# A change to a kernel

A Trainium2 kernel in raw Bass. Each change is traced through the code before it is run; then its result is given, and at the end why.

## The inputs

From the reference program:

~~~python
D_MODEL = 1024
BATCH = 1
SEQ = 512
DEPTH = 2
GRID_W = 64
CTX_LEN = 256
HEAD_DIM = 64
ATTN_DIM = D_MODEL // 2
N_Q_HEADS = ATTN_DIM // HEAD_DIM
N_KV_HEADS = N_Q_HEADS // 4
Q_PER_KV = N_Q_HEADS // N_KV_HEADS
KV_DIM = N_KV_HEADS * HEAD_DIM
GMLP_DIM = D_MODEL - ATTN_DIM
GMLP_GROUP_DIM = 128
N_GMLP_GROUPS = GMLP_DIM // GMLP_GROUP_DIM
CHUNK = 128
MIX_DIM = ATTN_DIM + GMLP_DIM
IN_DIM = ATTN_DIM + 2 * KV_DIM + 2 * GMLP_DIM
FF_DIM = 4 * D_MODEL
Q_BLOCK = 128
ROPE_THETA = 10000.0
EPS = 1e-6
N_MOD = 6
D_MIX = 1024
MLA_HEADS = 6
MLA_Q_RANK = 256
MLA_KV_RANK = 128
MLA_NOPE = 64
MLA_ROPE = 32
MLA_V = 64
POOL_WINDOWS = (2, 4, 8, 16)
POOL_GROUP = 64
POOL_WIDTH = POOL_GROUP * len(POOL_WINDOWS)
FOX_HEADS = 6
FOX_HEAD_DIM = 64
FOX_GATE_BIAS_INIT = 2.0
BLOCK_Q = 128
D_FF = 2816
IN_Q_A = MLA_Q_RANK
IN_KV_A = MLA_KV_RANK
IN_K_ROPE = MLA_ROPE
IN_POOL = POOL_WIDTH
IN_FOX_QKV = 3 * FOX_HEADS * FOX_HEAD_DIM
IN_FOX_F = FOX_HEADS
_drawn_inputs = setup_inputs
def setup_inputs(seed=0):
    out = dict(first_inputs(seed))
    for name, value in second_inputs(seed + 1).items():
        if name != "x":
            out[name + "_2"] = value
    return out
def setup_inputs(seed=0):
    import zlib
    import numpy as np
    out = dict(_drawn_inputs(seed))
    spreads = {}
    factors = {'ctx': 3.222,
     'norm1_g': 4.04,
     'q_norm_g': 8.0,
     'k_norm_g': 8.0,
     'gmlp_norm_g': 6.942,
     'b_spatial': 7.113,
     'norm2_g': 2.79,
     'ffn1_norm_2': 8.0,
     'mix_norm_2': 7.382,
     'q_a_norm_2': 8.0,
     'kv_a_norm_2': 21.626,
     'pool_scale_2': 8.0,
     'ffn2_norm_2': 8.0,
     'final_norm_2': 7.877}
    for name, (base, spread) in spreads.items():
        noise = np.random.default_rng([zlib.crc32(name.encode()), seed]).standard_normal(out[name].shape)
        drawn = base * np.exp(spread * noise) if base else spread * noise
        out[name] = __import__('jax').numpy.asarray(drawn.astype(out[name].dtype))
    for name, factor in factors.items():
        out[name] = (out[name] * factor).astype(out[name].dtype)
    return out
~~~

## The kernel

This version passes the check below. Parts that the changes do not touch are left out, as marked.

~~~python
import math
import numpy as np
import concourse.bass as bass
from concourse import mybir
F32 = mybir.dt.float32
F32R = mybir.dt.float32r
ALU = mybir.AluOpType
ACT = mybir.ActivationFunctionType
AX = mybir.AxisListType
P = 128
D = 1024
KD = D // P
# ... lines 13 to 79 left out
def build_program(nc, a, out):
    from contextlib import ExitStack
    ctx = ExitStack()
    with ctx:
# ... lines 84 to 164 left out
        names = ("w_hi w_lo chunk_done z_taken gate_taken up_taken silu_ready relu_ready t_ready mid_hi mid_lo r_taken "
                 "sq_done sq_part sq_last rs_col rs_diag rs_cast sumsq sum_ready root_ready rstd_ready norm_t h_hi h_lo "
                 "warm_zero mod_used mod_taken mod_turned mod_added fd_free macc msum madd ws_turned ws_copied g_turned g_var g_root g_rs g_hat g_mixed gm_t gm_hi gm_lo "
                 "k_ms k_root k_rs k_n q_ms q_root q_rs q_rot q_fin k_his k_los q_his q_los v_turned v_copied "
                 "s_ready s_max p_exp p_inv p_norm p_turned pt_act pt_dve pv_done ao_hi ao_lo "
                 "mla_sq mla_ms mla_root mla_n mla_q mla_qc mla_kr mla_qf mla_k mla_kc mla_v mla_vc "
                 "fox_vt fox_vc fox_a fox_e fox_c c_hi c_lo c_rows sel_done o_zero r_const bd_zero pool_s pool_m pool_y pool_t pool_hi pool_lo "
# ... lines 172 to 182 left out
        for n in ("z_taken", "r_taken", "t_ready", "relu_ready", "mid_lo"):
            totals[n] = 2
        totals["gate_taken"] = totals["up_taken"] = totals["silu_ready"] = totals["h_lo"] = 1
        class Stage:
            def __init__(self, kind, counts, chunks=0, **spec):
                self.kind, self.spec = kind, spec
                self.chunk0 = sum(s.chunks for s in stages)
                self.chunks = chunks
                self.base = dict(totals)
                for n, k in counts.items():
                    totals[n] += k
                stages.append(self)
            def __getattr__(self, n):
                return self.spec[n]
            def at(self, name, k):
                return self.base[name] + k
        def add_norm(sets, a_col, b_col, to_h=True, block2=False):
            compact = to_h and any(s.chunks for s in stages)
            n = 1 if compact else len(sets)
            counts = dict(rs_col=1, rs_diag=sum(W[s] // P for s in sets), rs_cast=len(sets)) if compact else dict(rstd_ready=n)
            Stage("norm", dict(counts, sum_ready=1, root_ready=n, norm_t=KD * len(sets), h_hi=KD * len(sets),
                               h_lo=KD * len(sets)), sets=sets, a_col=a_col, b_col=b_col, to_h=to_h, block2=block2, compact=compact)
        def col(r):
            return lambda s, m: pc[:, r + m:r + m + 1]
        def no_shift(s, m):
            return zero_col[:, 0:1]
        Stage("setup", {})
        Stage("mod", {})
        for l in range(L):
            both = ("lat", "ctx")
            more = both if l < L - 1 else ("lat",)
            def a_col(i, l=l):
                return lambda s, m: gains[:, l, i, 0 if s == "lat" else 1, m:m + 1]
            def b_col(i, l=l):
                return lambda s, m: modv[:, l, 24 * i + m, (0 if s == "lat" else 1):(1 if s == "lat" else 2)]
            def gate(i, l=l):
                return lambda s, m: modv[:, l, bass.ds(24 * i + 16 + m, 1), 0 if s == "lat" else 1]
            add_norm(both, a_col(0), b_col(0))
            Stage("linear_z", dict(z_taken=14, ws_turned=1, ws_copied=1, g_turned=2, g_var=2, g_root=2, g_rs=2, g_hat=2, g_mixed=2,
                                   gm_t=4, ws_loaded=80, k_ms=1, k_root=1, k_rs=1, k_n=2, q_ms=2, q_root=2, q_rs=2, q_rot=5, q_fin=5,
                                   k_his=4, k_los=4, q_his=2, q_los=2, v_turned=1, v_copied=1), 14, w="w_in", l=l, sets=both, more=more)
            heads_qk = stages[-1]
            ahead = None
            for s in more[::-1]:
                nq = W[s] // P
                keys = C + T if s == "lat" else C
                U = 8 * nq
                groups = U * (2 if keys > BANK else 1)
                n_prep = 6 if s == "lat" else 8
                Stage("attention", dict(s_ready=U, s_max=U, p_exp=U, p_inv=U, p_norm=U, p_turned=groups, q_his=n_prep, q_los=n_prep,
                                        pt_act=groups // 2, pt_dve=groups // 2, pv_done=U // 2,
                                        ao_hi=4, ao_lo=4, gm_hi=4 * len(more) * (s == "lat"), gm_lo=4 * len(more) * (s == "lat")),
                      first=True, s=s, l=l, nq=nq, heads=8, qk=heads_qk, ahead=ahead, leads=s != "lat", last_keys=s == more[-1],
                      gm=[(s2, g) for s2 in more for g in range(4)] if s == "lat" else [])
                ahead = stages[-1]
            Stage("linear_r", dict(r_taken=8, sumsq=1, sq_part=1, sq_last=len(more)), 8, src="w_out", l=l, sets=more, gate=gate(0), group=None,
                  final=True, kt=KD, prep=None, block2=False)
            add_norm(more, a_col(1), b_col(1))
            for g in range(FF1_GROUPS):
                Stage("linear_sqrelu", dict(relu_ready=8, t_ready=8, mid_hi=8, mid_lo=8), 8, l=l, sets=more, group=g)
                last = g == FF1_GROUPS - 1
                ends = last and l == L - 1
                split_sq = len(more) * (last and not ends)
                Stage("linear_r", dict(r_taken=8, sumsq=1 * last, norm_t=8 * ends, h_hi=8 * ends, h_lo=8 * ends,
                                       sq_part=int(split_sq > 0), sq_last=split_sq), 8,
                      src="w_ff2", l=l, sets=more, gate=gate(1), group=g, final=last, kt=KD,
                      prep=(R_F1, hh_lat, hl_lat) if ends else None, block2=ends)
        lat = ("lat",)
        for l in range(L):
            def half(s, m):
                return 0.5
            def one(s, m):
                return 1.0
            for part in ("ffn1", "mix", "ffn2"):
                if part == "mix":
                    Stage("linear_z2", dict(z_taken=16, sum_ready=1, root_ready=1, rstd_ready=1), 16, l=l, sets=lat)
                    z2 = stages[-1]
                    Stage("mixer2", dict(bd_zero=1, c_hi=1, q_his=4, q_los=4, pool_s=1, pool_m=2, pool_y=2, pool_t=2, pool_hi=2, pool_lo=2, fox_vt=3,
                                         fox_vc=3, fox_a=1, fox_e=2, fox_c=1, mla_sq=3, mla_ms=2, mla_root=2, mla_n=3, mla_q=6,
                                         mla_qc=6, mla_kr=1, mla_qf=6, mla_k=3, mla_kc=12, mla_v=4, mla_vc=4, rf_loaded=48,
                                         mla_loaded=128, bd_loaded=64), l=l)
                    mixer = z2.spec["mixer"] = stages[-1]
                    U = 12 * TT
                    Stage("attention", dict(s_ready=U, s_max=U, p_exp=U, p_inv=U, p_norm=U, p_turned=U, q_his=20, q_los=20, sel_done=6, o_zero=4, c_rows=4, c_lo=4, pt_act=U,
                                            pv_done=U // 2, ao_hi=6, ao_lo=6),
                          first=False, s="lat", l=l, nq=TT, heads=12, mixer=mixer, z2=z2, ahead=None, leads=False)
                    att = stages[-1]
                    Stage("linear_r", dict(r_taken=8, sumsq=1, norm_t=8, h_hi=8, h_lo=8), 8, src="w_out_2", l=l, sets=lat,
                          gate=one, group=None, final=True, kt=KD, prep=(R_F2 + KD * l, h2h, h2l), block2=True, attention=att)
                else:
                    for g in range(F2_GROUPS):
                        n1 = int(g == 0)
                        Stage("linear_glu", dict(gate_taken=FG, up_taken=FG, silu_ready=FG, t_ready=FG, mid_hi=FG, mid_lo=FG,
                                                 sum_ready=n1, root_ready=n1, rstd_ready=n1), 2 * FG, l=l, sets=lat,
                              group=g, part=part, x=(h2h, h2l) if part == "ffn2" else (hh_lat, hl_lat))
                        last = g == F2_GROUPS - 1
                        if part == "ffn1":
                            prep = (R_MX + KD * l, hh_lat, hl_lat)
                        else:
                            prep = (R_F1 + KD * (l + 1), hh_lat, hl_lat) if l < L - 1 else None
                        k = 8 * (last and prep is not None)
                        tail = last and prep is None
                        Stage("linear_r", dict(r_taken=8, sumsq=1 * last, norm_t=k, h_hi=k, h_lo=k, sq_part=1 * tail,
                                               sq_last=1 * tail, y_ready=8 * tail, y_turned=1 * tail), 8,
                              src=part + "_w_down_2", l=l, sets=lat, gate=half, group=g, final=last, kt=FG,
                              prep=prep if last else None, block2=True, tail=tail)
        Stage("finish", dict(sum_ready=1, root_ready=1, rs_col=1, y_turned=1, y_copied=TT, y_scaled=TT))
        linear = [s for s in stages if s.chunks]
        n_chunks = sum(s.chunks for s in stages)
        def kt_of(st):
            return st.spec.get("kt", KD)
        def next_kt(st):
            i = linear.index(st)
            return kt_of(linear[i + 1]) if i + 1 < len(linear) else None
        def chunk_pairs(eng, st, body):
            n = st.chunks // 2
            if n > 1:
                with eng.Fori(0, n - 1) as i:
                    body(i * 2, kt_of(st))
            body(st.chunks - 2, next_kt(st))
        MB = 512
        feed_blocks, feed_pieces, feed_of, feed_ends, feed_right = [], [], {}, {}, {}
        def feed(st, blocks, per_chunk):
            first = len(feed_pieces)
            feed_ends[id(st)] = range(len(feed_blocks), len(feed_blocks) + len(blocks))
            for l, b in blocks:
                for k0 in range(0, KD, 2):
                    feed_pieces.append((len(feed_blocks), k0))
                feed_right[len(feed_blocks)] = st.kind == "linear_sqrelu"
                feed_blocks.append((l, b))
            for c, n in enumerate(per_chunk):
                feed_of[id(st), c] = range(first, first + n)
                first += n
            assert first == len(feed_pieces)
        later = [(1, b) for b in range(12)]
        for st in stages:
            if st.kind == "linear_z" and st.l == 0:
                feed(st, [(0, 4), (0, 5), (0, 6), (0, 7)], [2 if c in (3, 5, 7, 9) else 1 for c in range(12)])
            elif st.kind == "linear_r" and st.src == "w_out" and st.l == 0:
                feed(st, [(0, 8), (0, 9)], [1] * 8)
            elif st.kind == "linear_sqrelu" and st.l == 0 and st.group == 0:
                feed(st, [(0, 10), (0, 11)], [1] * 8)
            elif st.kind in ("linear_sqrelu", "linear_r") and st.l == 0 and later and st.spec.get("src", "w_ff2") == "w_ff2":
                feed(st, [later.pop(0), later.pop(0)], [1] * 8)
        assert not later and len(feed_blocks) == 20
        def feeds(st):
            return id(st) in feed_ends
        def conds_of(l, b):
            return 2 if l == 0 or b < 4 else 1
        def turned_sums(n):
            return n >= 6
        def sum_bank(n, c):
            first, second = ((0, 4), (1, 5)) if feed_right[n] else ((2, 6), (3, 7))
            if conds_of(*feed_blocks[n]) == 1:
                return first[n % 2]
            return (first, second)[n % 2][c]
        def feed_piece(n):
            a0 = 1024 * (n % 3)
            home = scr[:, 2048 + a0:3072 + a0] if feed_pieces[n][0] < 4 else z[:, 5120 + a0:6144 + a0]
            return home.rearrange("p (k m) -> p k m", k=2)
        def feed_acc(n, c):
            if n < 4:
                a0 = 10240 + 1024 * (n % 2) + MB * c
                return scr[:, a0:a0 + MB]
            a0 = 8192 + 1024 * (n % 2) + MB * c
            return z[:, a0:a0 + MB]
        def tile_ds(i):
# ... lines 350 to 376 left out
            return bank(b)[:, 0:8 * nt].rearrange("p (t h) -> p t h", h=8)[:, :, 2 * i0:2 * i1]
        def q_scales(sets, i0, i1):
            nt = TT + CT * ("ctx" in sets)
            return rq[:, 0:nt, 2 * i0:2 * i1]
        def q_scale(st, u):
            hd, qt = unit(st, u)
            t = qt + (TT if st.s == "ctx" else 0)
            return rq[:, t, hd:hd + 1]
        k_all = scr[:, 5120:5888]
        v_all = scr[:, 6656:7424].rearrange("p (t f) -> p t f", t=6)
        wq_b = scr[:, 0:1536].rearrange("p (k h m) -> p k h m", k=2, h=MLA_H)
        wkv_b = scr[:, 11392:12160].rearrange("p (a h f) -> p a h f", a=2, h=MLA_H)
        mla_kt = [scr[:, 1920 + 512 * i:2432 + 512 * i] for i in range(6)]
        mla_qt = [scr[:, 4992 + 512 * i:5504 + 512 * i] for i in range(6)]
        mla_sq = [scr[:, 8064 + 512 * i:8576 + 512 * i] for i in range(3)]
        mla_rs = [scr[:, 9600 + 512 * i:10112 + 512 * i] for i in range(2)]
        mla_tb = z[:, 10240:10752]
        pool_bd = scr[:, 11136:11392].rearrange("p (j m) -> p j m", j=2)
        ctx_hi, ctx_lo = ctx_scr[:, 0:2048], ctx_scr[:, 2048:4096]
        pool_a = ctx_lo[:, 0:1024].rearrange("p (j t) -> p j t", j=2)
        pool_b = ctx_lo[:, 1024:2048].rearrange("p (j t) -> p j t", j=2)
        fox_t = [ctx_hi[0:FOX_H, 512 * i:512 * i + 512] for i in range(4)]
        v_mla = z[:, 16 * T:16 * T + 4 * 384].rearrange("p (t f) -> p t f", t=4)
        x_free = x_ctx[:].rearrange("p k t -> p (k t)")
        def att_p(st, u, n):
            if st.first:
                p0 = (7424, 8192, 3584, 4352)[u % 4]
                return scr[:, p0:p0 + n]
            return (scr[:, 8064:8576], scr[:, 8576:9088], x_free[:, 512:1024], x_free[:, 1024:1536], x_free[:, 1536:2048])[u % 5][:, 0:n]
        def att_pt(st, u, c0, c1):
            p0 = (8960 + 768 * (u % 4)) if st.first else 9088 + 512 * (u % 4)
            return scr[:, p0 + c0:p0 + c1]
        norm_rs = {"lat": scr[:, 0:512], "ctx": scr[:, 512:768]}
        rs_diag = {"lat": scr[:, 0:512], "ctx": scr[:, 512:768]}
        sq_late = {"lat": z[:, 1536:2048], "ctx": z[:, 3584:3840]}
        norm_tmp = [scr[:, 768 + 512 * i:1280 + 512 * i] for i in range(2)]
        sq_tmp = {"lat": z[:, 0:512], "ctx": z[:, 512:768]}
        sq_sum = {"lat": z[:, 768:1280], "ctx": z[:, 1280:1536]}
        rstd2, sq_sum2 = x_free[:, 0:512], x_free[:, 512:1024]
        prep_tmp = [x_free[:, 1024:1536], x_free[:, 1536:2048]]
        glu_t, glu_silu, glu_gate, glu_up, sq_tmp2 = [z[:, 8192 + 512 * i:8704 + 512 * i] for i in range(5)]
        ff_t = {"lat": [z[:, 2048:2560], z[:, 2560:3072]], "ctx": [z[:, 3072:3328], z[:, 3328:3584]]}
        ff_r = {"lat": [z[:, 3584:4096], z[:, 4096:4608]], "ctx": [z[:, 4608:4864], z[:, 4864:5120]]}
        def splits_sum(st):
            return st.final and (not st.block2 or tail(st))
        def tail(st):
            return st.spec.get("tail", False)
        def y_tile(m):
            return z[:, 512 * m:512 * m + 512]
        def y_bank(t, half):
            return ((0, 1, 4, 5), (6, 7, 2, 3))[half][t]
        Y_SUMS = 384
        def late_square(st, s):
            return glu_up if st.block2 else sq_late[s]
        def running_sum(st, s):
            return sq_sum2 if st.block2 else sq_sum[s]
        def rs_cols(sets):
            return rs_col[:, 0:sum(W[s] // P for s in sets)]
        def rs_home(st, s):
            if not st.compact:
                return norm_rs[s]
            return bank({"lat": 2, "ctx": 6}[s], W[s])
        def n_keys(st, qt):
            if st.first:
                return C + T if st.s == "lat" else C
            return (qt + 1) * P
        def key_groups(st, qt):
            n = n_keys(st, qt) // P
            return [range(0, min(4, n))] + ([range(4, n)] if n > 4 else [])
        def unit(st, u):
            pair, r = divmod(u, 2 * st.nq)
            return 2 * pair + r % 2, r // 2
        def pair_ends(st, u):
            return u % (2 * st.nq) == 2 * st.nq - 1
        def pair_bank(st, pair):
            return bank(6 + pair % 2, st.nq * P)
        def all_groups(st):
            found = []
            for u in range(st.heads * st.nq):
                for kts in key_groups(st, unit(st, u)[1]):
# ... lines 457 to 463 stand in the diff
            return st.heads * st.nq
        def steps(st, more):
            return range(units_of(st) + (0 if st.leads else more))
        def older(st, u, back):
            if u >= back:
                return (st, u - back) if u - back < units_of(st) else (None, 0)
            before = st.ahead
            if before and u - back + units_of(before) >= 0:
                return before, u - back + units_of(before)
            return None, 0
        def lag(st):
            return 3 if st.first else 4
        def s_slot(st, u, n):
            if st.first:
                b = 2 * (u % 2)
            else:
                b = 2 + u % 2 if u < S_WIDE else u % 4
            return ps[:, b * BANK:b * BANK + n]
        def s_depth(st, u):
            return 2 if st.first or u < S_WIDE else 4
        def prepares(st, u):
            pair, r = divmod(u, 2 * st.nq)
            at = ((1, 3) if st.nq > 2 else (0, 2)) if st.first or pair > 1 else (3, 5)
            if r not in at:
                return None
            hd = 2 * pair + 2 + at.index(r)
            if st.first:
                if hd < st.heads:
                    return st.s, hd
                return ("lat", hd - st.heads) if st.s == "ctx" else None
            return hd if hd < st.heads else None
        def low_behind(st):
            return 2 if st.nq > 2 else 1
        def q_rows(s, hd):
            r = 64 * (hd % 2)
            q = q_hl[hd % 4]
            return zt(hd // 2, s)[r:r + 64, :], q[r:r + 64, 0:W[s]], q[64 - r:128 - r, 0:W[s]]
        def scr_tile(a0):
            return scr_r[:, a0:a0 + T]
        def split2(hd):
            if hd < MLA_H:
                qh, kh = ((h2h[:, 6, :], h2h[:, 7, :]), (h2l[:, 1, :], h2l[:, 2, :]),
                          (hl_ctx[:, 0:2, :], hl_ctx[:, 2:4, :]), (hl_ctx[:, 4:6, :], hl_ctx[:, 6:8, :]),
                          (hh_ctx[:, 0:2, :], hh_ctx[:, 2:4, :]), (hh_ctx[:, 4:6, :], hh_ctx[:, 6:8, :]))[hd]
                if hd >= 2:
                    qh, kh = (x.rearrange("p k t -> p (k t)") for x in (qh, kh))
                return [qh, scr_tile(4992 + T * hd), kh, scr_tile(1920 + T * hd)]
            f = hd - MLA_H
            if f % 4 == 1:
                return [scr_tile(T * j) for j in range(3)] + [scr_tile(11136)]
            if f % 4 == 3:
                return [scr_tile(1920 + T * j) for j in range(4)]
            t = (hl_ctx if f % 4 == 0 else hh_ctx)[:].rearrange("p k t -> p (k t)")
            return [t[:, T * j:T * j + T] for j in range(4)]
        def split2_of(hd):
            qh, ql, kh, kl = split2(hd)
            if hd < MLA_H:
                own, q, k = slice(0, MLA_D), mla_qt[hd], mla_kt[hd]
            else:
                f = hd - MLA_H
                own, q, k = slice(64 * (f % 2), 64 * (f % 2) + 64), zt(5 + f // 2), zt(8 + f // 2)
            return [(q[own], qh[own], ql[own]), (k[own], kh[own], kl[own])]
        def bias_rows(hd):
            o = 64 - 64 * ((hd - MLA_H) % 2)
            return o, [t[o:o + 64] for t in split2(hd)]
        def k_part(s):
            return k_all[:, C:C + T] if s == "lat" else k_all[:, 0:C]
        Z2_TILES = (2, 0, 1, 14, 3, 4, 11, 12, 13, 5, 8, 6, 9, 7, 10)
        Z2_AHEAD = 10
        PART = 6
        S_WIDE = 32
        def chunk_of(u):
            return Z2_AHEAD + u // PART
        def chunk_ends(u):
            c = chunk_of(u) - 1
            return c if u and u % PART == 0 and c < len(Z2_TILES) else None
        def next_split(u):
            if u < 0:
                return None
            c = 16 if u == S_WIDE - 1 else chunk_ends(u) and chunk_ends(u) + 1
# ... lines 544 to 565 left out
        def mixed_tile(st, k):
            if st.block2 and k < 2:
                return out_home(st.attention, k)
            return hh_lat[:, k, :], hl_lat[:, k, :]
        with nc.Block() as block:
            @block.sync
            def _(sp):
# ... lines 573 to 585 left out
                def load_pieces(st, c):
                    for n in feed_of.get((id(st), c), ()):
# ... lines 588 to 591 left out
                        if n == 16:
                            ctx_att = [s for s in stages if s.kind == "attention"][0]
                            sp.wait_ge(S["q_los"], ctx_att.at("q_los", 8))
# ... lines 595 to 703 left out
            def _(pe):
# ... lines 705 to 828 left out
                def beside_units(st, u):
# ... lines 830 to 870 left out
                    if u == S_WIDE - 2:
# ... lines 872 to 887 left out
                for st in stages:
# ... lines 889 to 1134 left out
                                    wl = w_lo_sb[:, c, k * P:(k + 1) * P]
                                    hi, lo = mixed_tile(st, k)
                                    nc.tensor.matmul(dst, wl, hi, start=(k == order[0]), stop=False)
                                    nc.tensor.matmul(dst, wh, lo, start=False, stop=False)
                                    mm = nc.tensor.matmul(dst, wh, hi, start=False, stop=(k == order[7]))
                                if "ctx" in st.sets:
                                    mm = products(bank(down_banks["ctx"] + c, C), c, KD, hh_ctx, hl_ctx, C)
                                mm.then_inc(S["chunk_done"], 1)
                            if st.block2:
                                run_mixed(st, taken)
                            else:
                                run_linear(st, taken, down_banks, h, splits=[(2, st.chunks, st.sets)])
                        elif tail(st):
                            run_linear(st, taken, down_banks, mid2, inputs="mid_lo", splits=[(0, 2, st.sets)])
                            for c in (2, 4, 6):
                                run_linear(st, taken, down_banks, mid2, splits=[(c, c + 2, st.sets)])
                                if c == 4:
                                    turn_y(st, range(4), range(TT))
                            turn_y(st, (4, 5), (0, 1))
                            pe.wait_ge(S["r_taken"], st.at("r_taken", 7))
                            turn_y(st, (4, 5), (2,))
                            turn_y(st, (6,), (0, 1, 2))
                            pe.wait_ge(S["r_taken"], st.at("r_taken", 8))
                            turn_y(st, (4, 5, 6), (3,))
                            turn_y(st, (7,), (0, 1, 2)).then_inc(S["y_turned"], 1)
                        else:
                            run_linear(st, taken, down_banks, mid1 if st.src == "w_ff2" else mid2, inputs="mid_lo")
                        sums_of(st, (2, 6), "r_taken")
                    elif st.kind == "attention":
                        if st.first:
                            pe.wait_ge(S["z_taken"], st.at("z_taken", 0))
                            pe.wait_ge(S["gm_t"], st.at("gm_t", 0))
                            pe.wait_ge(S["v_copied"], st.at("v_copied", 0))
                        else:
                            pe.wait_ge(S["r_const"], 4)
                            pe.wait_ge(S["mla_vc"], st.mixer.at("mla_vc", 4))
                        U = st.heads * st.nq
                        def scores(u):
                            hd, qt = unit(st, u)
                            n = n_keys(st, qt)
                            if st.at("p_exp", u + 1 - s_depth(st, u)) > 0:
                                pe.wait_ge(S["p_exp"], st.at("p_exp", u + 1 - s_depth(st, u)))
                            if not st.first and u in (S_WIDE, S_WIDE + 1):
                                pe.wait_ge(S["z_taken"], st.z2.at("z_taken", len(Z2_TILES)))
                            dst = s_slot(st, u, n)
                            if st.first and u == 1:
                                pe.wait_ge(S["q_root"], st.at("q_root", -1))
                                if st.l == 0:
                                    pe.wait_ge(S["madd"], 5)
                            if st.first:
                                if qt == 0:
                                    pe.wait_ge(S["q_los"], st.at("q_los", hd - 1))
                                    pe.wait_ge(S["k_los"], st.qk.at("k_los", 2 + 2 * (hd // 4)))
                                q = q_hl[hd % 4][:, qt * P:(qt + 1) * P]
                                for c0 in range(0, n, BANK):
                                    c1 = min(n, c0 + BANK)
                                    nc.tensor.matmul(dst[:, c0:c1], q, k_hi[:, hd // 4, c0:c1], start=True, stop=False)
                                    mm = nc.tensor.matmul(dst[:, c0:c1], q, k_lo[hd // 4][:, c0:c1], start=False, stop=True)
                            else:
                                if qt == 0:
                                    pe.wait_ge(S["q_los"], st.at("q_los", 2 * hd - 2))
                                    if hd >= MLA_H:
                                        f = hd - MLA_H
                                        pe.wait_ge(S["sel_done"], st.at("sel_done", f + 1))
                                        if f < 4:
                                            pe.wait_ge(S["c_rows"], st.at("c_rows", f + 1))
                                            pe.wait_ge(S["c_lo"], st.at("c_lo", f + 1))
                                r1 = MLA_D if hd < MLA_H else P
                                qh, ql, kh, kl = split2(hd)
                                t0, t1 = qt * P, (qt + 1) * P
                                nc.tensor.matmul(dst, ql[0:r1, t0:t1], kh[0:r1, 0:n], start=True, stop=False)
                                nc.tensor.matmul(dst, qh[0:r1, t0:t1], kl[0:r1, 0:n], start=False, stop=False)
                                nc.tensor.matmul(dst, qh[0:r1, t0:t1], kh[0:r1, 0:n], start=False, stop=False)
                                mm = nc.tensor.matmul(dst[:, n - P:n], ident_r[:], mask_r[:], start=False, stop=True)
                            mm.then_inc(S["s_ready"], 1)
                        def turn_p(st, v):
                            groups = all_groups(st)
                            pe.wait_ge(S["p_norm"], st.at("p_norm", v + 1))
                            p = att_p(st, v, n_keys(st, unit(st, v)[1]))
                            for i, (w, kts) in enumerate(groups):
# ... lines 1215 to 1221 stand in the diff
                                    mm = nc.tensor.transpose(bank(4 + i % 2)[:, j * P:(j + 1) * P], p[:, kt * P:(kt + 1) * P],
                                                             ident)
                                mm.then_inc(S["p_turned"], 1)
                        def values(st, v):
                            groups = all_groups(st)
                            hd, qt = unit(st, v)
                            pair = hd // 2
                            done = sum(w <= v for w, _ in groups)
                            for act in (True, False):
                                n = "pt_act" if act else "pt_dve"
                                if copies(st, done, act):
                                    pe.wait_ge(S[n], st.at(n, copies(st, done, act)))
                            if st.first and pair == 0 and qt == 0:
                                pe.wait_ge(S["q_fin"], st.at("q_fin", 0))
                                pe.wait_ge(S["q_root"], st.at("q_root", 0))
                            if not st.first and qt == 0 and pair < 2:
                                pe.wait_ge(S["mla_qc"], st.mixer.at("mla_qc", 3 + pair))
                                pe.wait_ge(S["mla_qf"], st.mixer.at("mla_qf", 3 + pair))
                            if not st.first and v == 2 * st.nq * (MLA_H // 2) + 1:
                                pe.wait_ge(S["fox_vc"], st.mixer.at("fox_vc", 3))
                            if qt == 0 and st.at("ao_lo", pair - 1) > 0:
                                pe.wait_ge(S["ao_lo"], st.at("ao_lo", pair - 1))
                            nk = n_keys(st, qt) // P
                            for kt in range(nk):
                                for r in range(2):
                                    if st.first:
                                        val = v_all[:, kt, 64 * (hd // 4):64 * (hd // 4) + 64]
                                    elif hd < MLA_H:
                                        val = v_mla[:, kt, P * pair + 64 * r:P * pair + 64 * r + 64]
                                    else:
                                        c0 = kt * P + 64 * r
                                        val = zt(11 + (hd - MLA_H) // 2)[:, c0:c0 + 64]
                                    mm = nc.tensor.matmul(pair_bank(st, pair)[64 * r:64 * r + 64, qt * P:(qt + 1) * P], val,
                                                          att_pt(st, v - 1 + r, kt * P, (kt + 1) * P), start=(kt == 0),
                                                          stop=(kt == nk - 1))
                            mm.then_inc(S["pv_done"], 1)
                        for u in steps(st, lag(st) + 2):
                            if u < U:
                                scores(u)
                                if not st.first:
                                    beside_units(st, u)
                            old, v = older(st, u, lag(st))
                            if old:
                                turn_p(old, v)
                            old, v = older(st, u, lag(st) + 2)
                            if old and v % 2:
                                values(old, v)
                    elif st.kind == "finish":
                        pe.wait_ge(S["sumsq"], st.at("sumsq", 0))
                        for t in range(TT):
                            mm = nc.tensor.matmul(bank(y_bank(3, 1))[:, Y_SUMS + t:Y_SUMS + t + 1], sq_sum2[:, t * P:(t + 1) * P],
                                                  konst[:, K_AVG_D:K_AVG_D + 1], start=True, stop=True)
                        mm.then_inc(S["sum_ready"], 1)
                        pe.wait_ge(S["root_ready"], st.at("root_ready", 1))
                        turn_y(stages[-2], (7,), (3,)).then_inc(S["y_turned"], 1)
            @block.scalar
            def _(act):
                def split(g, slot, kt, width=None):
                    if kt is None:
                        return
                    width = width or kt * P
                    if not isinstance(g, int) or g >= 2:
                        act.wait_ge(S["chunk_done"], g - 1)
                    turn = turns(g, slot)
                    act.wait_ge(w_loaded[slot], turn)
                    nc.scalar.activation(w_hi_sb[:, slot, 0:width], w_raw[:, slot, 0:width], ACT.Copy
                                         ).then_inc(S["w_hi"], 1)
                def turns(g, slot):
                    return (g + (2 - slot)) * 8
                def root(dst, src):
                    return nc.scalar.activation(dst, src, ACT.Sqrt, bias=eps_col[:, 0:1])
                def deferred_root(st):
                    use_table(ACT.Sqrt)
                    act.wait_ge(S["sum_ready"], st.at("sum_ready", 1))
                    root(rstd2, bank(4)).then_inc(S["root_ready"], 1)
                table_cols = iter(range(32))
                def use_table(func):
                    c = next(table_cols)
                    nc.scalar.activation(table_out[:, c:c + 1], zero_col[:], func)
                def hi_copy(dst, src, bias=None):
# ... lines 1302 to 1304 left out
                def prepare(qk, s, hd):
# ... lines 1306 to 1310 left out
                    hi_copy(hi, q).then_inc(S["q_his"], 1)
# ... lines 1312 to 1324 left out
                def beside_units(st, u):
# ... lines 1326 to 1341 left out
                    if u == S_WIDE:
# ... lines 1343 to 1348 left out
                def prepare2(st, hd):
                    mx = st.mixer if st.kind == "attention" else st
# ... lines 1351 to 1361 left out
                    for x, hi, lo in split2_of(hd):
                        hi_copy(hi, x).then_inc(S["q_his"], 1)
                    if MLA_H <= hd < MLA_H + 4:
                        o = bias_rows(hd)[0]
                        act.wait_ge(S["o_zero"], st.at("o_zero", hd - MLA_H + 1))
                        hi_copy(split2(hd)[2][o:o + FOX_H], zt(15)[0:FOX_H, :]).then_inc(S["c_rows"], 1)
# ... lines 1368 to 1372 left out
                for st in stages:
# ... lines 1374 to 1599 left out
                    elif st.kind == "attention":
                        if not st.ahead:
                            use_table(ACT.Exp)
                        U = st.heads * st.nq
                        groups = all_groups(st)
                        def copy_parts(st, w):
                            for i, (v, kts) in enumerate(all_groups(st)):
                                if v == w and on_act(st, i):
                                    act.wait_ge(S["p_turned"], st.at("p_turned", i + 1))
                                    if v >= 4 or st.ahead:
                                        act.wait_ge(S["pv_done"], st.at("pv_done", v // 2 - 1))
                                    nc.scalar.activation(pt_dst(st, v, kts), pt_src(i, kts), ACT.Copy
                                                         ).then_inc(S["pt_act"], 1)
                        for u in steps(st, lag(st) + 3):
# ... lines 1614 to 1616 left out
                            if u < U:
                                n = n_keys(st, unit(st, u)[1])
                                act.wait_ge(S["s_max"], st.at("s_max", u + 1))
                                if u > lag(st):
                                    done = sum(v < u - lag(st) for v, _ in groups)
                                    act.wait_ge(S["p_turned"], st.at("p_turned", done))
                                elif st.ahead:
                                    act.wait_ge(S["p_turned"], st.at("p_turned", u - lag(st)))
                                i = u % (lag(st) + 1)
                                nc.scalar.activation(att_p(st, u, n), s_slot(st, u, n), ACT.Exp, bias=nmax[:, i:i + 1],
                                                     scale=q_scale(st, u) if st.first else 1.0,
                                                     accum_out=rsum[:, i:i + 1]).then_inc(S["p_exp"], 1)
                            old, v = older(st, u, lag(st) + 3)
                            if old and pair_ends(old, v) and (old is not st or v < U - 1):
# ... lines 1631 to 1634 left out
                            if u < U and prepares(st, u):
# ... lines 1636 to 1639 left out
                            if not st.first and u < U:
# ... lines 1641 to 1653 left out
            def _(dve):
# ... lines 1655 to 1721 left out
                def prepare(n, s, hd):
                    q, hi, lo = q_rows(s, hd)
                    dve.wait_ge(S["q_his"], n)
                    low(lo, q, hi).then_inc(S["q_los"], 1)
                def prepare2(st, n, hd):
                    for j, (x, hi, lo) in enumerate(split2_of(hd)):
                        dve.wait_ge(S["q_his"], n + j)
                        low(lo, x, hi).then_inc(S["q_los"], 1)
                    if MLA_H <= hd < MLA_H + 4:
                        o = bias_rows(hd)[0]
                        dve.wait_ge(S["o_zero"], st.at("o_zero", hd - MLA_H + 1))
                        low(split2(hd)[2][o + 32:o + 32 + FOX_H], zt(15)[0:FOX_H, :], fox_cr[0:FOX_H, :]
                            ).then_inc(S["c_lo"], 1)
# ... lines 1735 to 1761 left out
                def beside_units(st, u):
# ... lines 1763 to 1778 left out
                    if u == S_WIDE + 2:
# ... lines 1780 to 1791 left out
                for st in stages:
# ... lines 1793 to 1877 left out
                    elif st.kind == "linear_z":
# ... lines 1879 to 1924 left out
                        for c in range(st.chunks):
# ... lines 1926 to 1964 left out
                            if c == 13:
                                turn(2, 3, zt(2))
                                for hd in range(2):
                                    prepare(st.at("q_his", hd + 1), "ctx" if "ctx" in st.more else "lat", hd)
# ... lines 1969 to 1975 left out
                    elif st.kind == "linear_z2":
# ... lines 1977 to 1983 left out
                        for c in range(Z2_AHEAD):
# ... lines 1985 to 2001 left out
                            if c == 8:
                                prepare2(mx, mx.at("q_his", 1), 0)
                                prepare2(mx, mx.at("q_his", 3), 1)
# ... lines 2005 to 2108 left out
                    elif st.kind == "attention":
                        U = st.heads * st.nq
                        n_prep = 0
                        def copy_parts(st, w):
                            for i, (v, kts) in enumerate(all_groups(st)):
                                if v == w and not on_act(st, i):
                                    dve.wait_ge(S["p_turned"], st.at("p_turned", i + 1))
                                    if v >= 4 or st.ahead:
                                        dve.wait_ge(S["pv_done"], st.at("pv_done", v // 2 - 1))
                                    nc.vector.tensor_copy(pt_dst(st, v, kts), pt_src(i, kts)).then_inc(S["pt_dve"], 1)
# ... lines 2119 to 2122 left out
                        for u in steps(st, lag(st) + 3):
                            if not st.first:
                                ahead_of_unit(st, u)
                            if u < U:
                                n = n_keys(st, unit(st, u)[1])
                                i = u % (lag(st) + 1)
                                dve.wait_ge(S["s_ready"], st.at("s_ready", u + 1))
# ... lines 2130 to 2135 left out
                                o.then_inc(S["s_max"], 1)
                            old, v = older(st, u, 1)
                            if old:
                                i = v % (lag(st) + 1)
                                dve.wait_ge(S["p_exp"], st.at("p_exp", u))
                                nc.vector.reciprocal(rinv[:, i:i + 1], rsum[:, i:i + 1]).then_inc(S["p_inv"], 1)
# ... lines 2142 to 2149 left out
                            if 0 <= w < U and prepares(st, w):
                                if st.first:
                                    n_prep += 1
                                    prepare(st.at("q_his", n_prep), *prepares(st, w))
                                else:
                                    n_prep += 2
                                    prepare2(st, st.at("q_his", n_prep - 1), prepares(st, w))
                            if not st.first and u < U:
# ... lines 2158 to 2161 left out
                            if old and pair_ends(old, v) and (old is not st or v < U - 1):
# ... lines 2163 to 2174 left out
            def _(pool):
# ... lines 2176 to 2196 left out
                for st in stages:
# ... lines 2198 to 2208 left out
                    elif st.kind == "attention":
                        for v in range(st.heads * st.nq):
# ... lines 2211 to 2213 left out
                            pool.wait_ge(S["p_inv"], st.at("p_inv", v + 1))
                            nc.gpsimd.tensor_scalar(pr, pr, rinv[:, i:i + 1], 0.0, ALU.mult, ALU.add).then_inc(S["p_norm"], 1)
                            if not st.first and v + 2 < st.heads * st.nq and (prepares(st, v + 2) or 0) >= MLA_H:
                                f = prepares(st, v + 2) - MLA_H
                                o, (qh, ql, kh, kl) = bias_rows(MLA_H + f)
                                pool.wait_ge(S["p_norm"], st.at("p_norm", v + 1))
                                if f < 4:
                                    nc.gpsimd.memset(ql.bitcast(F32), 0.0)
                                    nc.gpsimd.memset(kl.bitcast(F32), 0.0)
                                    nc.gpsimd.memset(kh.bitcast(F32), 0.0).then_inc(S["o_zero"], 1)
                                nc.gpsimd.tensor_copy(qh, sel_b[o:o + 64, f:f + 1].to_broadcast([64, T])
                                                      ).then_inc(S["sel_done"], 1)
                                pool.wait_ge(S["sel_done"], st.at("sel_done", f + 1))
# ... lines 2227 to 2262 left out
~~~

## The check

Each version is built for the chip and then run in the instruction-level simulator with its race detector on. The run must end, and the outputs must be finite and agree with the reference within bounds. A version can fail by a data race, a semaphore race, a deadlock, NaN or inf, wrong values, a read of memory that it has not written, or a refusal by the build. The simulator fills memory that was never written with NaN and refuses most reads of bytes that still belong to an earlier tile.

## Change 1, to the kernel above

~~~diff
--- before.py
+++ after.py
@@ -457,7 +457,7 @@
                     found.append((u, kts))
             return found
         def on_act(st, i):
-            return i % 2 == 0 if st.first else True
+            return i % 2 == 0 if st.first or i >= S_WIDE else True
         def copies(st, i, act):
             return sum(on_act(st, j) == act for j in range(i))
         def units_of(st):
@@ -1215,7 +1215,7 @@
                                 if w != v:
                                     continue
                                 if i >= 2 or st.ahead:
-                                    act = on_act(st, i)
+                                    act = on_act(st, i if st.ahead else i - 2)
                                     n = "pt_act" if act else "pt_dve"
                                     pe.wait_ge(S[n], st.at(n, copies(st, i - 1, act)))
                                 for j, kt in enumerate(kts):
~~~

### Trace

1. The diff, in order.
   - Hunk 1: `on_act` now alternates by parity for `st.first or i >= S_WIDE`. It decides which engine copies transposed P out of banks 4 and 5 into `att_pt`, and which of `pt_act` / `pt_dve` is incremented. `copies` inherits the change.
   - Hunk 2: in `turn_p`, the wait before a transpose picks its engine from `i - 2` when there is no `st.ahead`. It touches only the PE wait on `pt_act` / `pt_dve`.

2. Which stages change? The conditional parses as `(i % 2 == 0) if (st.first or i >= 32) else True`. First-block stages keep pure parity. Second-block attention has `heads=12, nq=TT`. T is 512, so TT is 4 and U = 48. `n_keys` is at most 512, so `key_groups` gives one group per unit and i = u. Groups 0..31 stay on ScalarE. Of 32..47, the even eight stay and the odd eight (33, 35, ..., 47) go to VectorE.

3. Does the new wait index guard the right bank? Bank `4 + i % 2` was last used by group i - 2.
   - i = 32: on_act(30) is True; copies(31, True) = 31 covers group 30.
   - i = 33: on_act(31) is True; copies(32, True) = 32 covers group 31.
   - i = 34: on_act(32) is True; copies(33, True) = 33 covers group 32.
   - i = 35: on_act(33) is False; copies(34, False) = 1 covers group 33.
   - i = 47: on_act(45) is False; copies(46, False) = 7 covers 33..45.
   First-block stages: i and i - 2 have one parity, so nothing moves. With the first layer's bases this wait is sound.

4. Can a VectorE write to `att_pt` overtake a reader? The slot is `u % 4`. For v = 33 the DVE waits `pv_done` at v//2 - 1 = 15, so pairs up to units 28,29 are done, which covers v - 4 = 29. `values` loops over both engines: at v = 35, done = 36, so it waits pt_act 34 and pt_dve 2. At v = 47 it waits 40 and 8. The reader side closes through `if copies(st, done, act)`. Where the DVE calls `copy_parts` is left out; if it skips this stage, group 33 is never copied and PE stops there.

5. Is the copy legal on VectorE? It reads PSUM and writes SBUF, which the Trainium skill allows. Bank sharing with PE is governed by the waits of step 3 and by `p_turned`.

6. Do the declared totals agree with the increments? The second attention stage declares `pt_act=U`, and no `pt_dve`. These feed `totals[n] += k`, and each later stage takes `self.base = dict(totals)`. Call the base of its first instance A for pt_act and B for pt_dve. Declared after it: A + 48 and B. Real increments in it: 32 + 8 = 40 on pt_act and 8 on pt_dve, so the semaphores hold A + 40 and B + 8. The diff alters neither declaration.

7. Is there a later instance that uses the base? The stage sits under `for l in range(L)` with `part == "mix"`. L's own line is left out, but DEPTH = 2, `later = [(1, b) ...]` and the `l < L - 1` branches fit L = 2. Both first-block layers come before, so the only attention stage with a wrong base is the second block's l = 1. No printed line clears or tops up the two semaphores between them.

8. Layer 1, first trips. PE transposes groups 0 and 1 without a wait (`i >= 2 or st.ahead` is false; `ahead=None`). ScalarE copies both: pt_act goes from A + 40 to A + 42. At step u = 6, PE reaches group i = 2: act is True, and copies(st, 1, True) = 1, so it waits for pt_act >= A + 48 + 1 = A + 49. ScalarE's next copy, group 2, waits for `p_turned` at 3, which only PE's transpose of group 2 supplies. PE waits at A + 42 for A + 49. Neither can move.

9. Could the surplus on pt_dve cause a race first? It would let a later PE wait for base B pass 8 early, at group 35 and beyond. PE is stuck at group 2 before any `values` call of that stage (the first is at step 7), so this is never reached. In layer 0 the bases are right, so no early pass exists there. Any unseen wait for the full 48 of pt_act after layer 0 would only stop the run earlier, in the same manner.

10. Weighing. The wait rewrite and slot reuse hold up in layer 0. The stage declaration still counts 48 ScalarE copies where 40 happen, and the second layer's first guarded transpose then waits for a value that depends on itself. That holds on every schedule, ahead of the loosened pt_dve wait. The forecast is a hang with PE, ScalarE and then the rest blocked.

Verdict before the run: it deadlocks (chance of passing: 3 in 100).

### Result

The version deadlocked.

~~~text
DeadlockException: Deadlock detected!
simulate(): machine quiescent with 44 timeline(s) still parked — deadlock:
  core 0 I-10655: parked on SemWait { wait: SyncWait { sync_type: semaphore, id: 166, ant_name: Some("pt_act"), wait_mode: sem_ge_imm, wait_value: Some(121), wait_reg: None }, receive_overhead_ns: 29 }
  core 0 I-1248: parked on SemWait { wait: SyncWait { sync_type: semaphore, id: 101, ant_name: Some("w_lo"), wait_mode: sem_ge_imm, wait_value: Some(389), wait_reg: None }, receive_overhead_ns: 0 }
  core 0 I-15405: parked on SemWait { wait: SyncWait { sync_type: semaphore, id: 165, ant_name: Some("p_turned"), wait_mode: sem_ge_imm, wait_value: Some(195), wait_reg: None }, receive_overhead_ns: 8 }
[cut]
~~~

## Trying a fix

Steps 6 and 8 found it. `pt_act` 121 is 72 + 48 + 1, against 114 reached; `p_turned` 195 is 144 + 48 + 3, ScalarE's wait. The listing is cut. The declaration must supply 40 and 8; `S_WIDE` is assigned later, so literals serve.

~~~diff
--- before.py
+++ after.py
@@ -264,5 +264,5 @@
                     mixer = z2.spec["mixer"] = stages[-1]
                     U = 12 * TT
-                    Stage("attention", dict(s_ready=U, s_max=U, p_exp=U, p_inv=U, p_norm=U, p_turned=U, q_his=20, q_los=20, sel_done=6, o_zero=4, c_rows=4, c_lo=4, pt_act=U,
+                    Stage("attention", dict(s_ready=U, s_max=U, p_exp=U, p_inv=U, p_norm=U, p_turned=U, q_his=20, q_los=20, sel_done=6, o_zero=4, c_rows=4, c_lo=4, pt_act=U - 8, pt_dve=8,
                                             pv_done=U // 2, ao_hi=6, ao_lo=6),
                           first=False, s="lat", l=l, nq=TT, heads=12, mixer=mixer, z2=z2, ahead=None, leads=False)
~~~

Layer 1 now starts from the 112 `pt_act` increments really made, so its first guarded transpose waits for 113, and the `pt_dve` base rises by the eight VectorE copies. Layer 0 reached its end with the same split, which shows that VectorE's copies are issued. The remaining risk is a left-out wait with its own count, or a race in layer 1 that the hang hid; both look unlikely. Chance of passing: 90 in 100.

The patched version passed the check.

By the code, the bookings now equal the 40 and 8 increments in both layers. The pass bears this out for layer 0, whose bookings set the base of layer 1's waits; no later attention stage builds on layer 1's. The patched version was not run on a chip. The patch cures the fault, adds no order beyond what the split needs and gives up no part of the change. The rewritten wait in `turn_p` was not tested apart from the new split. The declaration's literal 8 follows from `S_WIDE` and has to be recounted if that number changes.

## Why change 1 failed

A stage's declared counts have to equal its increments, because `totals[n] += k` turns them into the base of the next stage's waits. Before the change every second-block copy was ScalarE's, so `pt_act=U` without `pt_dve` was exact. By the code, a chip would hang as well: the Trainium skill's page on debugging hangs lists unsatisfiable semaphore waits as a cause.

The trace in hindsight. The forecast before the first run was right, and steps 6 to 8 decided it. The layer count in step 7 was inferred because L's line is left out; the stop in a second instance settles it. Step 4 left open where VectorE calls `copy_parts`; a layer 0 without those copies would stop earlier, with PE at a wait on `pt_dve`, so the result settles that too. The `pt_dve` surplus of step 9 (80 held against a base of 72) was not reached; the patched version does not have it.

To carry over. When a change moves semaphore increments from one engine's semaphore to another's, recount the declared totals of each stage that it affects, and test the waits of the later stages that build their bases on them: a total declared too high can hang them, and one declared too low can let them pass early.
